# A change to a kernel

A Trainium2 kernel in raw Bass. Each change is traced through the code before it is run; then its result is given, and at the end why.

## The inputs

From the reference program:

~~~python
D_MODEL = 1024
BATCH = 1
SEQ = 128
DEPTH = 2
DEC_BATCH = 1
DEC_SEQ = 256
PAST_LEN = 128
GRID_W = 64
N_MIXERS = 2
N_DIFF = (DEPTH + 1) // 2
N_MLA = DEPTH // 2
N_MOD = 9
D_FF = 2816
DIFF_HEADS = 8
DIFF_HD = 64
DIFF_VD = 2 * DIFF_HD
MLA_HEADS = 16
MLA_NOPE = 64
MLA_ROPE = 32
MLA_QK = MLA_NOPE + MLA_ROPE
MLA_VD = 64
Q_RANK = 768
KV_RANK = 256
ROPE_THETA = 10000.0
EPS = 1e-6
Q_BLOCK = 128
DIFF_SCALE = DIFF_HD ** -0.5
MLA_SCALE = MLA_QK ** -0.5
kernel_name = "diffmla_macaron_adaln_prefix_step"
~~~

The reference program's inputs, by name, type and shape:

~~~text
x_prompt: float32 [1, 128, 1024]
x_sample: float32 [1, 256, 1024]
c: float32 [1, 1024]
cache_diff_k: float32 [1, 1, 128, 8, 2, 64]
cache_diff_v: float32 [1, 1, 128, 8, 128]
cache_mla_ckv: float32 [1, 1, 128, 256]
cache_mla_kpe: float32 [1, 1, 128, 32]
c_ctx: float32 [1024]
w_mod: float32 [2, 1024, 9216]
b_mod: float32 [2, 9216]
norm_g: float32 [2, 3, 1024]
ffn_w_in: float32 [2, 2, 1024, 5632]
ffn_w_out: float32 [2, 2, 2816, 1024]
diff_w_qkv: float32 [1, 1024, 3072]
diff_q_norm: float32 [1, 64]
diff_k_norm: float32 [1, 64]
diff_lambda: float32 [1, 4, 64]
diff_subln: float32 [1, 128]
diff_w_o: float32 [1, 1024, 1024]
mla_w_down: float32 [1, 1024, 1056]
mla_q_a_norm: float32 [1, 768]
mla_kv_a_norm: float32 [1, 256]
mla_w_q_up: float32 [1, 768, 1536]
mla_w_kv_up: float32 [1, 256, 2048]
mla_q_norm: float32 [1, 96]
mla_k_norm: float32 [1, 96]
mla_w_o: float32 [1, 1024, 1024]
~~~

## The kernel

This version passes the check below. Parts that the changes do not touch are left out, as marked.

~~~python
import math
from contextlib import ExitStack
import concourse.bass as bass
from concourse import mybir
import numpy as np
F32 = mybir.dt.float32
F32R = mybir.dt.float32r
ALU = mybir.AluOpType
ACT = mybir.ActivationFunctionType
AX = mybir.AxisListType
D = 1024
FF = 2816
P = 128
# ... lines 14 to 19 stand in the diff
NB = T // P
EPS = 1e-6
DEPTH = 2
DIFF_HEADS, DIFF_HD, DIFF_VD = 8, 64, 128
MLA_HEADS, NOPE, ROPE, MLA_VD = 16, 64, 32, 64
QK = NOPE + ROPE
Q_RANK, KV_RANK = 768, 256
DIFF_SCALE = DIFF_HD ** -0.5
MLA_SCALE = QK ** -0.5
LAM_INIT = 0.8 - 0.6 * math.exp(-0.3 * 0)
ROW = 512
_ORDER = [("in", 0, KF, 16 * P), ("out", 0, 2 * KD, 11 * P), ("qkv", 0, 12, 4 * ROW), ("wo", 0, 4, 16 * P),
          ("in", 1, KF, 16 * P), ("out", 1, 2 * KD, 11 * P), ("in", 2, KF, 16 * P), ("out", 2, 2 * KD, 11 * P),
          ("down", 0, 4, 4 * ROW), ("qup", 0, 8, 3 * T), ("kvup", 0, 2, 4 * ROW), ("wo", 1, 4, 16 * P),
          ("in", 3, KF, 16 * P), ("out", 3, 2 * KD, 11 * P)]
PHASE = {}
_n = 0
for _name, _i, _count, _width in _ORDER:
    PHASE[_name, _i] = (_n, _count, _width)
    _n += _count
PANELS = _n
# ... lines 41 to 51 stand in the diff
        for ph, count in (("in", KF), ("out", 2 * KD)):
            for j in range(count):
                if (ph, g, j) == (name, f, m):
                    return n
# ... lines 56 to 60 left out
for _f in range(3):
    for _name, _count in (("in", KF), ("out", 2 * KD)):
        for _m in range(_count):
            _u = mods_before(_name, _f, _m)
            for _q in range(_u, _u + mod_units(_name, _f, _m)):
                MOD_AT[FIRST_MODS + _q // 2] = PHASE[_name, _f][0] + _m
def build_step(nc, d, o):
    ctx = ExitStack()
    with ctx:
        def sem(name):
            return ctx.enter_context(nc.semaphore(name))
# ... lines 72 to 79 stand in the diff
        w_lo = sb("w_lo", [P, SLOTS, 16 * P], F32R)
        hf = sb("hf", [P, 4, T])
        sg, prod = hf[:, 0:2, :], hf[:, 2:4, :]
        t1, t2 = (hf[:].rearrange("p a t -> p (a t)")[:, at:at + 512].rearrange("p (g e) -> p g e", g=8)
# ... lines 84 to 89 stand in the diff
        bmod = sb("bmod", [P, DEPTH * 72, 2])
        norm_g = sb("norm_g", [P, 6, KD, 2])
        gmul = sb("gmul", [P, KD, 2])
        gres = sb("gres", [P, KD, 2])
        ones = sb("ones", [P, P])
# ... lines 95 to 107 left out
        gm = sb("gm", [P, 2, QK])
# ... lines 109 to 116 left out
        kpw_hi = sb("kpw_hi", [P, KD, ROPE], F32R)
        kpw_lo = sb("kpw_lo", [P, KD, ROPE], F32R)
        early = ExitStack()
        cond = sb("cond", [P, 2, D], where=early)
# ... lines 121 to 131 stand in the diff
            dqT = sb("dqT", [P, DIFF_HEADS, T], where=part)
            dkT = sb("dkT", [P, DIFF_HEADS, 4 * P], where=part)
            with ExitStack() as part2:
                qn = sb("qn", [P, NB, D], where=part2)
                kn = sb("kn", [P, 4, D], where=part2)
                sq3 = sb("sq3", [P, NB, ROW], where=part2)
            with ExitStack() as part2:
# ... lines 139 to 181 left out
        squares_all = wm[:].rearrange("p a b -> p (a b)")[:, 0:KD * T].rearrange("p (k t) -> p k t", k=KD)
        ps = ctx.enter_context(nc.psum_tensor("ps", [P, 8, ROW], F32))
# ... lines 184 to 191 left out
        w_loaded = [sem(f"w_loaded{i}") for i in range(SLOTS)]
        w_hi_done = sem("w_hi_done")
        w_lo_done = sem("w_lo_done")
        panel_used = sem("panel_used")
        wmf_loaded = [sem(f"wmf_loaded{i}") for i in range(FIRST_MODS)]
        wm_loaded = [sem(f"wm_loaded{i}") for i in range(WM_SLOTS)]
# ... lines 198 to 206 left out
        var_ready = sem("var_ready")
        rstd_ready = sem("rstd_ready")
        bc_ready = sem("bc_ready")
        h_tmp = sem("h_tmp")
        h_lat = sem("h_lat")
        h_ctx = sem("h_ctx")
# ... lines 213 to 218 stand in the diff
        g_ready = sem("g_ready")
        lam_step = sem("lam_step")
        lam_exp = sem("lam_exp")
        dve = sem("dve")
# ... lines 223 to 285 left out
        def src_of(name, i):
            arr = d[{"in": "w_in", "out": "w_out", "qkv": "w_qkv", "wo": "w_o", "down": "w_down",
                     "qup": "w_qup", "kvup": "w_kvup"}[name]]
            return arr[i] if name in ("in", "out", "wo") else arr
# ... lines 290 to 295 stand in the diff
            if t < 12:
                return mqT[:, 4 * (t // 3):4 * (t // 3) + 4, (t % 3) * P:(t % 3 + 1) * P]
            g, slot = divmod(t - 12, 4)
            return mkT[0:QK, 4 * g:4 * g + 4, slot * P:(slot + 1) * P]
# ... lines 300 to 309 left out
        def h_val(n, k):
            return KD * n + k + 1
# ... lines 312 to 315 left out
        def _(sp):
            def load(n, name, i, at):
                slot, width = n % SLOTS, PHASE[name, i][2]
                if n >= SLOTS:
                    sp.wait_ge(panel_used, n - SLOTS + 1)
                sp.dma_start(w_raw[:, slot, 0:width], src_of(name, i)[at]).then_inc(w_loaded[slot], 16)
            def load_mod(q):
                j = q - FIRST_MODS
                if j >= WM_SLOTS:
                    sp.wait_ge(mod_step, 2 * (q - WM_SLOTS + 1))
                sp.dma_start(wm[:, j % WM_SLOTS, :], d["w_mod"][q]).then_inc(wm_loaded[j % WM_SLOTS], 16)
# ... lines 327 to 355 left out
        def _(pool):
            nc.gpsimd.memset(ident[:], 0.0).then_inc(pool_consts, 1)
            nc.gpsimd.memset(ones[:], 1.0).then_inc(pool_consts, 1)
# ... lines 359 to 361 left out
            def norm(n):
                pool.wait_ge(var_ready, n + 1)
                nc.gpsimd.tensor_tensor(rstd[:], var[:], nhalf[:, 0:NB], ALU.pow).then_inc(rstd_ready, 1)
# ... lines 365 to 367 left out
            for h in range(DIFF_HEADS + 1):
                if h < DIFF_HEADS:
# ... lines 370 to 375 left out
                    nc.gpsimd.tensor_tensor(onrm[:, h % 2], oraw[:, h % 2],
                                            orin[:, h % 2, :].unsqueeze(2).to_broadcast([P, NB, DIFF_VD]),
                                            ALU.mult).then_inc(on_done, 1)
                if h >= 1:
                    pool.wait_ge(oT_hi, h)
                    nc.gpsimd.tensor_tensor(h_lo[:, h - 1, :], otf[:, (h - 1) % 2, :],
                                            h_hi[:, h - 1, :].bitcast(F32), ALU.subtract).then_inc(oT_lo, 1)
# ... lines 383 to 388 left out
            for j in range(KD):
                pool.wait_ge(cT_hi, j + 1)
                src = hf[:, j % 4, :] if j < 6 else ckvf[:, j - 6, :]
                nc.gpsimd.tensor_tensor(h_lo[:, j, :], src, h_hi[:, j, :].bitcast(F32),
                                        ALU.subtract).then_inc(cT_lo, 1)
            norm(5)
        @block.scalar
        def _(act):
            def high(n):
                name, i, width = PANEL[n]
                slot = n % SLOTS
                act.wait_ge(w_loaded[slot], 16 * (n // SLOTS + 1))
                if n >= SLOTS:
                    act.wait_ge(panel_used, n - SLOTS + 1)
                nc.scalar.activation(w_hi[:, slot, 0:width], w_raw[:, slot, 0:width], ACT.Copy).then_inc(w_hi_done, 1)
            def high_of(name, i, k):
# ... lines 405 to 416 stand in the diff
                    latents(n, k, gmul[:, k, 1:2], modc[:, shift + k, 1:2])
                    h_high(n, k)
                    if n == 0 and k < SLOTS:
# ... lines 420 to 453 stand in the diff
                    act.wait_ge(nm_ready, u + 1)
                    for j, (qb, at, slots) in enumerate(pieces(u)):
                        cols = slice(at, at + len(slots) * P)
                        for c in range(2):
                            n = 2 * j + c
                            nc.scalar.activation(e[:, u % 3, c, cols], ps[:, 2 * (u % 3) + c, cols], ACT.Exp,
                                                 bias=nm[:, u % 3, n:n + 1], scale=DIFF_SCALE,
                                                 accum_out=rs[:, u % 3, n:n + 1]).then_inc(exp_done, 1)
                act.wait_ge(dve_consts, 1)
                for c in range(6):
# ... lines 464 to 474 left out
                    act.wait_ge(panel_used, base + 2 * c + 2)
                    if c < 4:
# ... lines 477 to 480 left out
                        nc.scalar.activation(rms[:, 0:24], ssq[:, 0:24], ACT.Sqrt, bias=epsc[:, 0:1],
                                             scale=1.0 / DIFF_HD).then_inc(rms_done, 1)
                    else:
                        for blk in range(NB):
                            nc.scalar.activation(v_all[:, 1 + blk, (c - 4) * ROW:(c - 3) * ROW], ps[:, b0 + blk, :],
                                                 ACT.Copy).then_inc(v_done, 1)
# ... lines 487 to 493 left out
                def evac_aT(u):
# ... lines 495 to 498 left out
                    nc.scalar.activation(aT[:, u % 2, 0:n], ps[:, 6, 0:n], ACT.Copy).then_inc(at_done, 1)
# ... lines 500 to 504 left out
                def out_head(h):
                    act.wait_ge(oT_f, h + 1)
                    nc.scalar.activation(h_hi[:, h, :], otf[:, h % 2, :], ACT.Copy).then_inc(oT_hi, 1)
# ... lines 508 to 520 left out
            def mla():
# ... lines 522 to 540 left out
                for c in range(4):
# ... lines 542 to 547 left out
                    nc.scalar.activation(rms[:, 0:12], ssq[:, 0:12], ACT.Sqrt, bias=epsc[:, 0:1],
                                         scale=1.0 / QK).then_inc(mrms_done, 1)
# ... lines 550 to 565 left out
                def key_roots(half):
                    act.wait_ge(mred_done, 5 + half)
                    nc.scalar.activation(rms[:, 0:32], ssq[:, 0:32], ACT.Sqrt, bias=epsc[:, 0:1],
                                         scale=1.0 / QK).then_inc(mrms_done, 1)
# ... lines 570 to 582 left out
                def exps(u):
                    act.wait_ge(mnm_ready, u + 1)
                    for j, (qb, at, slots) in enumerate(pieces(u)):
                        cols = slice(at, at + len(slots) * P)
                        nc.scalar.activation(me[:, u % 3, cols], ps[:, u % 4, cols], ACT.Exp,
                                             bias=nm[:, u % 3, j:j + 1], scale=MLA_SCALE,
                                             accum_out=rs[:, u % 3, j:j + 1]).then_inc(mexp_done, 1)
                def evac_aT(u):
# ... lines 591 to 594 left out
                    nc.scalar.activation(maT[:, u % 2, 0:n], ps[:, 4 + u % 2, 0:n], ACT.Copy).then_inc(mat_done, 1)
# ... lines 596 to 611 left out
            nc.scalar.activation(cond[:], cond[:], ACT.Silu).then_inc(cond_ready, 1)
            act.wait_ge(x_in, 16)
            nc.scalar.activation(squares_all, x[:], ACT.Square).then_inc(x_squared, 1)
            norm(0, 0, 0)
            ffn_in(0)
            ffn_out(0)
            act.wait_ge(panel_used, PHASE["qkv", 0][0])
            act.wait_ge(mod_step, 2 * FIRST_MODS + mods_before("in", 1, 0))
            act.dma_start(kn[:, 0, :], d["cache_k"]).then_inc(diff_in, 16)
# ... lines 621 to 632 stand in the diff
            act.dma_start(cck[:], d["cache_ckv"]).then_inc(mla_in, 16)
# ... lines 634 to 642 stand in the diff
            nc.vector.memset(epsc[:], EPS).then_inc(dve_consts, 1)
            nc.vector.memset(nhalf[:], -0.5).then_inc(dve_consts, 1)
            def low(n):
                width = PANEL[n][2]
                slot = n % SLOTS
                v.wait_ge(w_hi_done, n + 1)
                nc.vector.tensor_tensor(w_lo[:, slot, 0:width], w_raw[:, slot, 0:width],
                                        w_hi[:, slot, 0:width].bitcast(F32), ALU.subtract).then_inc(w_lo_done, 1)
            def low_of(name, i, k):
                low(PHASE[name, i][0] + k)
            def mod_half(q, s, panel, loaded, before):
# ... lines 654 to 657 left out
                nc.vector.scalar_tensor_tensor(mod_prod[:] if s == 0 else panel, panel, 1.0, cond[:, s, :],
                                               ALU.mult, ALU.mult,
                                               accum_out=modc[:, q, s:s + 1]).then_inc(mod_step, 1)
# ... lines 661 to 667 left out
            def gain(ins):
                gain_count[0] += 1
                ins.then_inc(gains, 1)
                v.wait_ge(gains, gain_count[0])
            def one_plus_scale(layer, part, ks):
                scale = 72 * layer + 24 * part + 8
                gain(nc.vector.scalar_tensor_tensor(gmul[:, ks], modc[:, scale + ks.start:scale + ks.stop, :], 1.0,
                                                    norm_g[:, 3 * layer + part, ks], ALU.add, ALU.mult))
            def norm_gains(layer, part):
                shift = 72 * layer + 24 * part
                v.wait_ge(mod_step, 2 * (shift + 16))
                gain(nc.vector.tensor_tensor(modc[:, shift:shift + 16, :], modc[:, shift:shift + 16, :],
                                             bmod[:, shift:shift + 16, :], ALU.add))
                one_plus_scale(layer, part, slice(0, KD))
            def residual_gains(layer, part, factor):
                gate = 72 * layer + 24 * part + 16
                v.wait_ge(mod_step, 2 * (gate + 8))
                gain(nc.vector.tensor_tensor(modc[:, gate:gate + 8, :], modc[:, gate:gate + 8, :],
                                             bmod[:, gate:gate + 8, :], ALU.add))
# ... lines 687 to 704 stand in the diff
                v.wait_ge(small_in, 32)
                after = {2: (0,), 3: (1, 2, 3), 4: (4,), 5: (5,), 6: (6,), 7: (7,)}
                for k in range(KD):
                    for s, q in enumerate((KD + k, k)):
# ... lines 709 to 711 left out
                    for q in (KD + k, k):
                        gain(nc.vector.tensor_tensor(modc[:, q, :], modc[:, q, :], bmod[:, q, :], ALU.add))
# ... lines 714 to 721 left out
                    if 3 <= k < 3 + SLOTS:
                        low(k - 3)
                h_low(0, KD - 1)
            def norm(n, layer, part):
                shift = 72 * layer + 24 * part
                invert(n)
                for k in range(KD):
                    scaled(n, k)
                    if k:
                        h_low(n, k - 1)
                    context(n, k, shift)
# ... lines 733 to 738 stand in the diff
                    v.wait_ge(sq_added, (rb // KD) * (KD - 1) + k - 1)
                nc.vector.tensor_tensor(sqacc[:], sqacc[:], square[:], ALU.add).then_inc(sq_added, 1)
            def update(k, bank):
                for s, seg in SEGS:
# ... lines 743 to 799 stand in the diff
                ins.then_inc(dve, 1)
                v.wait_ge(dve, count[0])
            def rope(X, groups, half, off, blk):
                r = 4 * half
                cos = ropes[:, 0, blk, off:off + r].unsqueeze(1).to_broadcast([P, groups, r])
# ... lines 805 to 809 left out
                nc.vector.tensor_tensor(a1, X, cos, ALU.mult)
                for h in range(2):
                    sh = sin[:, :, h, :].unsqueeze(1).to_broadcast([P, groups, 2, half])
                    ins = nc.vector.tensor_tensor(B4[:, :, :, h, :], X4[:, :, :, 1 - h, :], sh, ALU.mult)
                step(ins)
                step(nc.vector.tensor_tensor(X, a1, b1, ALU.add))
            def diff():
                for c in range(4):
# ... lines 818 to 821 left out
                    nc.vector.tensor_reduce(ssq[:, 0:24].rearrange("p (b g) -> p b g", b=NB),
                                            sq3[:].rearrange("p b (g e) -> p b g e", g=8), AX.X,
                                            ALU.add).then_inc(red_done, 1)
# ... lines 825 to 827 left out
                    for b in range(NB):
                        t8 = to[:, b, :].rearrange("p (g e) -> p g e", g=8)
                        nc.vector.tensor_tensor(t8, ps[:, b0 + b, :].rearrange("p (g e) -> p g e", g=8),
                                                rinv[:, 8 * b:8 * b + 8].unsqueeze(2).to_broadcast([P, 8, DIFF_HD]),
                                                ALU.mult).then_inc(*((proj_free, 1) if b == 2 else (dve, 1)))
# ... lines 833 to 836 left out
                    for b in range(NB):
                        t8 = to[:, b, :].rearrange("p (g e) -> p g e", g=8)
                        g8 = gq[:, is_k, :].unsqueeze(1).to_broadcast([P, 8, DIFF_HD])
                        ins = nc.vector.tensor_tensor(t8, t8, g8, ALU.mult)
# ... lines 841 to 854 left out
                def top(u):
                    v.wait_ge(s_ready, u + 1)
                    for j, (qb, at, slots) in enumerate(pieces(u)):
                        ins = nc.vector.tensor_reduce(mx[:, u % 3, 2 * j:2 * j + 2],
# ... lines 859 to 864 left out
                def mix(u):
# ... lines 866 to 871 left out
                    for j, (qb, at, slots) in enumerate(pieces(u)):
                        cols = slice(at, at + len(slots) * P)
                        ins = nc.vector.tensor_scalar(a2[:, cols], e[:, u % 3, 1, cols], ri2[:, u % 3, j:j + 1],
# ... lines 875 to 878 left out
                    for j, (qb, at, slots) in enumerate(pieces(u)):
                        cols = slice(at, at + len(slots) * P)
                        ins = nc.vector.scalar_tensor_tensor(a[:, u % 2, cols], e[:, u % 3, 0, cols],
# ... lines 882 to 919 left out
            def square_latent(n):
                lo, hi = ((0, ROW), (ROW, Q_RANK), (Q_RANK, D))[n]
                if n < 2:
                    v.wait_ge(cn_done, n + 1)
                for b in range(NB):
                    src = cn[:, b, lo:hi]
                    ins = nc.vector.scalar_tensor_tensor(msq3[:, b, lo % ROW:lo % ROW + hi - lo], src, 1.0, src,
                                                         ALU.mult, ALU.mult, accum_out=dss[:, b, n:n + 1])
                step(ins)
            def mla():
# ... lines 930 to 970 left out
                for c in range(4):
# ... lines 972 to 979 left out
                    for b in range(NB):
                        t4 = mqn[:, b, c * T:(c + 1) * T].rearrange("p (g e) -> p g e", g=4)
                        ins = nc.vector.tensor_tensor(t4, ps[:, b0 + b, 0:T].rearrange("p (g e) -> p g e", g=4),
# ... lines 983 to 988 left out
                    for b in range(NB):
                        t4 = mqn[:, b, c * T:(c + 1) * T].rearrange("p (g e) -> p g e", g=4)
                        ins = nc.vector.tensor_tensor(t4, t4, gm[:, 0, :].unsqueeze(1).to_broadcast([P, 4, QK]),
# ... lines 992 to 997 left out
                for half in range(2):
# ... lines 999 to 1009 left out
                    for b in range(4):
                        ins = nc.vector.tensor_tensor(mkn[:, half, b, :, 0:NOPE],
# ... lines 1012 to 1019 left out
                    for b in range(4):
                        ins = nc.vector.tensor_tensor(mkn[:, half, b, :, 0:NOPE], mkn[:, half, b, :, 0:NOPE],
# ... lines 1022 to 1028 left out
                def top(u):
                    v.wait_ge(ms_ready, u + 1)
                    for j, (qb, at, slots) in enumerate(pieces(u)):
                        ins = nc.vector.tensor_reduce(mx[:, u % 3, j:j + 1], ps[:, u % 4, at:at + len(slots) * P],
# ... lines 1033 to 1035 left out
                    nc.vector.tensor_scalar(nm[:, u % 3, 0:n], mx[:, u % 3, 0:n], -MLA_SCALE, None,
                                            ALU.mult).then_inc(mnm_ready, 1)
# ... lines 1038 to 1043 left out
                def scale(u):
# ... lines 1045 to 1049 left out
                    for j, (qb, at, slots) in enumerate(pieces(u)):
                        cols = slice(at, at + len(slots) * P)
                        ins = nc.vector.tensor_scalar(ma[:, u % 2, cols], me[:, u % 3, cols],
                                                      ri[:, u % 3, j:j + 1], None, ALU.mult)
                    ins.then_inc(ma_done, 1)
                for u in range(U + 2):
# ... lines 1056 to 1063 left out
                    if u >= 5 and u % 4 == 1:
                        pr = u // 4 - 1
                        bank = 6 + pr % 2
                        v.wait_ge(mpv_ready, 4 * pr + 4)
                        nc.vector.tensor_copy(h_hi[:, pr, :], ps[:, bank, 0:T]).then_inc(mo_hi, 1)
                        v.wait_ge(mo_hi, pr + 1)
                        nc.vector.tensor_tensor(h_lo[:, pr, :], ps[:, bank, 0:T],
                                                h_hi[:, pr, :].bitcast(F32), ALU.subtract).then_inc(mo_lo, 1)
            first_norm()
            v.wait_ge(params_in, 112)
            nc.vector.tensor_tensor(lamt[:], lamp[:, 0::2, :], lamp[:, 1::2, :], ALU.mult).then_inc(lam_step, 1)
            v.wait_ge(lam_step, 1)
            nc.vector.tensor_reduce(lams[:], lamt[:], AX.X, ALU.add).then_inc(lam_step, 1)
            nc.vector.tensor_copy(kpw_hi[:], kpw[:]).then_inc(kpw_done, 1)
            v.wait_ge(kpw_done, 1)
            nc.vector.tensor_tensor(kpw_lo[:], kpw[:], kpw_hi[:].bitcast(F32), ALU.subtract).then_inc(kpw_done, 1)
            ffn_in(0)
# ... lines 1081 to 1098 stand in the diff
            def mm3(out, l_hi, l_lo, r_hi, r_lo, first, last):
# ... lines 1100 to 1145 stand in the diff
                base = PHASE["out", f][0]
                rb = RES_BASE["out", f]
                kh = KF // 2
                for dc in range(KD):
                    if dc >= 2:
                        pe.wait_ge(x_done, rb + dc - 1)
                    for half in range(2):
                        n = base + 2 * dc + half
                        pe.wait_ge(w_lo_done, n + 1)
                        for k in range(kh):
                            if dc == 0 and (k == 0 or half and k == kh - 1):
                                pe.wait_ge(g_ready, KF * f + (kh if not half else KF - 1 if k == 0 else KF))
                            mm = mm3(ps[:, 6 + dc % 2, 0:T], *w_tile(n % SLOTS, k), g_hi[:, kh * half + k, :],
                                     g_lo[:, kh * half + k, :], half == 0 and k == 0, half == 1 and k == kh - 1)
                        mm.then_inc(panel_used, 1)
            def wo(layer, parts, before=None):
                base = PHASE["wo", layer][0]
                rb = RES_BASE["wo", layer]
                for j in range(4):
                    n = base + j
                    pe.wait_ge(w_lo_done, n + 1)
                    if j >= 2:
                        pe.wait_ge(x_done, rb + 2 * (j - 2) + 2)
                    if j % 2 == 0:
                        for k in range(KD):
                            if before is not None and j == 0:
                                before(k)
                            if j == 0:
                                pe.wait_ge(parts, k + 1)
                            for b in range(2):
                                mm = mm3(ps[:, 4 + b, 0:T], *w_tile(n % SLOTS, KD * b + k), h_hi[:, k, :],
                                         h_lo[:, k, :], k == 0, k == KD - 1)
                        mm.then_inc(panel_used, 1)
                    else:
                        for b in range(2):
                            for k in range(KD):
                                mm = mm3(ps[:, 2 + b, 0:T], *w_tile(n % SLOTS, KD * b + k), h_hi[:, k, :],
                                         h_lo[:, k, :], k == 0, k == KD - 1)
                            mm.then_inc(out_ready if b == 0 else panel_used, 1)
# ... lines 1185 to 1194 left out
            def diff():
                base = PHASE["qkv", 0][0]
                def half(c, kh):
                    n = base + 2 * c + kh
                    pe.wait_ge(w_lo_done, n + 1)
# ... lines 1200 to 1288 left out
            def mla():
# ... lines 1290 to 1380 left out
                pe.sem_inc(panel_used, 1)
# ... lines 1382 to 1431 left out
            pe.wait_ge(pool_consts, 3)
            norm(0)
            ffn_in(0, 0)
            ffn_out(0)
# ... lines 1436 to 1451 stand in the diff
    out = np.zeros((2, 2, P, 64 + ROPE), np.float32)
    tok = np.arange(256)
    for off, r in ((0, 64), (64, ROPE)):
        half = r // 4
# ... lines 1456 to 1516 left out
~~~

## The check

Each version is built for the chip and then run in the instruction-level simulator with its race detector on. The run must end, and the outputs must be finite and agree with the reference within bounds. A version can fail by a data race, a semaphore race, a deadlock, NaN or inf, wrong values, a read of memory that it has not written, or a refusal by the build. The simulator fills memory that was never written with NaN and refuses most reads of bytes that still belong to an earlier tile.

## Change 1, to the kernel above

~~~diff
--- before.py
+++ after.py
@@ -14,6 +14,7 @@
 KD = D // P
 KF = FF // P
 T = 384
+TX = T + 4
 LAT = slice(0, 256)
 CTX = slice(256, 384)
 SEGS = ((0, CTX), (1, LAT))
@@ -41,11 +42,11 @@
 SLOTS = 3
 MODS = DEPTH * 9 * KD
 FIRST_MODS = 2 * KD
-WM_SLOTS = 6
+WM_SLOTS = 5
 def mod_units(name, f, m):
     if name == "in":
-        return {0: 3, 1: 3 if m < 6 else 2, 2: 2, 3: 0}[f]
-    return 2 if f < 3 else 0
+        return {0: 3, 1: 3 if m > 2 else 0, 2: 3 if m > 2 else 0, 3: 0}[f]
+    return {0: 2, 1: 1, 2: 2 if m < 14 else 0, 3: 0}[f]
 def mods_before(name, f, m):
     n = 0
     for g in range(4):
@@ -72,8 +73,9 @@
         def sb(name, shape, dt=F32, where=ctx):
             return where.enter_context(nc.sbuf_tensor(name, shape, dt))
         x = sb("x", [P, KD, T])
-        h_hi = sb("h_hi", [P, KD, T], F32R)
-        h_lo = sb("h_lo", [P, KD, T], F32R)
+        hx_hi = sb("hx_hi", [P, KD, TX], F32R)
+        hx_lo = sb("hx_lo", [P, KD, TX], F32R)
+        h_hi, h_lo = hx_hi[:, :, 0:T], hx_lo[:, :, 0:T]
         w_hi = sb("w_hi", [P, SLOTS, 16 * P], F32R)
         with ExitStack() as part:
             w_raw = sb("w_raw", [P, SLOTS, 16 * P], where=part)
@@ -84,6 +86,7 @@
                   for at in (0, 2 * T))
         sqacc = sb("sqacc", [P, T])
         square = sb("square", [P, T])
+        wshift = sb("wshift", [P, 2, 4])
         var = sb("var", [P, NB])
         rstd = sb("rstd", [P, NB])
         modc = sb("modc", [P, DEPTH * 72, 2])
@@ -121,11 +124,16 @@
         ffn = ExitStack()
         wm = sb("wm", [P, WM_SLOTS, D], where=ffn)
         mod_prod = sb("mod_prod", [P, D], where=ffn)
+        hn = sb("hn", [P, 3, T], where=ffn)
         with ExitStack() as part:
             wm_first = sb("wm_first", [P, FIRST_MODS, D], where=part)
         with ExitStack() as part:
             g_hi = sb("g_hi", [P, KF, T], F32R, part)
             g_lo = sb("g_lo", [P, KF, T], F32R, part)
+        with ExitStack() as part:
+            sb("below_xg", [P, 3, T], where=part)
+            xg_hi = sb("xg_hi", [P, KD, TX], F32R, part)
+            xg_lo = sb("xg_lo", [P, KD, TX], F32R, part)
         ffn.close()
         with ExitStack() as part:
             v_all = sb("v_all", [P, 4, D], where=part)
@@ -213,6 +221,12 @@
         h_hi_done = sem("h_hi_done")
         h_lo_done = sem("h_lo_done")
         gains = sem("gains")
+        shift_ready = sem("shift_ready")
+        xg_hi_done = sem("xg_hi_done")
+        xg_lo_done = sem("xg_lo_done")
+        xg_used = sem("xg_used")
+        rb_ready = sem("rb_ready")
+        scaled_out = sem("scaled_out")
         silu_done = sem("silu_done")
         prod_ready = sem("prod_ready")
         g_hi_done = sem("g_hi_done")
@@ -290,6 +304,15 @@
         norms = [("in", 0), ("qkv", 0), ("in", 1), ("in", 2), ("down", 0), ("in", 3)]
         ffns = [("in", i) for i in range(4)]
         residuals = [("out", 0), ("wo", 0), ("out", 1), ("out", 2), ("wo", 1), ("out", 3)]
+        DEFER = {2: 0, 3: 1, 5: 2}
+        def xg_of(n):
+            return (hx_hi, hx_lo) if n == 3 else (xg_hi, xg_lo)
+        def xg_val(n, k):
+            return KD * DEFER[n] + k + 1
+        def temp(n, k):
+            return hn[:, k % 3, :] if n in DEFER else hf[:, k % 4, :]
+        def bank_pair(m):
+            return (0, 4, 2)[m % 3]
         RES_BASE = {ph: KD * n for n, ph in enumerate(residuals)}
         C_BANK = (0, 1, 2, 6, 7, 3, 6, 7)
         def mdst(t):
@@ -405,12 +428,16 @@
                 high(PHASE[name, i][0] + k)
             def latents(n, k, gm, shift):
                 act.wait_ge(h_tmp, KD * n + k + 1)
-                nc.scalar.activation(hf[:, k % 4, LAT], hf[:, k % 4, LAT], ACT.Identity, bias=shift,
+                nc.scalar.activation(temp(n, k)[:, LAT], temp(n, k)[:, LAT], ACT.Identity, bias=shift,
                                      scale=gm).then_inc(h_lat, 1)
+            def contexts(n, k, gm, shift):
+                act.wait_ge(h_tmp, KD * n + k + 1)
+                nc.scalar.activation(temp(n, k)[:, CTX], temp(n, k)[:, CTX], ACT.Identity, bias=shift,
+                                     scale=gm).then_inc(h_ctx, 1)
             def h_high(n, k):
                 act.wait_ge(h_lat, KD * n + k + 1)
                 act.wait_ge(h_ctx, KD * n + k + 1)
-                nc.scalar.activation(h_hi[:, k, :], hf[:, k % 4, :], ACT.Copy).then_inc(h_hi_done, 1)
+                nc.scalar.activation(h_hi[:, k, :], temp(n, k), ACT.Copy).then_inc(h_hi_done, 1)
             def norm(n, layer, part):
                 shift = 72 * layer + 24 * part
                 for k in range(KD):
@@ -420,34 +447,71 @@
                         high(k)
                     elif n > 0 and k == 4:
                         high_of(*norms[n], 2)
+            def xg_high(n, k):
+                act.wait_ge(shift_ready, 2 * DEFER[n] + 1)
+                for s, seg in SEGS:
+                    ins = nc.scalar.activation(xg_of(n)[0][:, k, seg], x[:, k, seg], ACT.Copy, scale=gmul[:, k, s:s + 1])
+                ins.then_inc(xg_hi_done, 1)
+            def late_norm(f, n, layer, part):
+                shift = 72 * layer + 24 * part
+                base = PHASE["in", f][0]
+                high(base + 2)
+                act.wait_ge(bc_ready, n + 1)
+                nc.scalar.activation(sqacc[:], ps[:, 6, 0:T], ACT.Copy).then_inc(rb_ready, 1)
+                for k in range(KD):
+                    latents(n, k, gmul[:, k, 1:2], modc[:, shift + k, 1:2])
+                    contexts(n, k, gmul[:, k, 0:1], modc[:, shift + k, 0:1])
+                    if n == 3:
+                        if k < KD - 1:
+                            act.wait_ge(xg_used, k + 1)
+                        else:
+                            act.wait_ge(panel_used, base + 2)
+                    h_high(n, k)
+                    if k == 5:
+                        high(base + 3)
+                for m in range(2):
+                    act.wait_ge(scaled_out, 2 * DEFER[n] + m + 1)
+                    for s, seg in SEGS:
+                        ins = nc.scalar.activation(sg[:, m, seg], sg[:, m, seg], ACT.Silu, bias=wshift[:, m, s:s + 1])
+                    ins.then_inc(silu_done, 1)
+                for m in range(2):
+                    act.wait_ge(prod_ready, KF * f + m + 1)
+                    nc.scalar.activation(g_hi[:, m, :], prod[:, m, :], ACT.Copy).then_inc(g_hi_done, 1)
             def squares(rb, k):
                 act.wait_ge(x_done, rb + k + 1)
                 if k > 1:
                     act.wait_ge(sq_added, (rb // KD) * (KD - 1) + k - 1)
                 nc.scalar.activation(square[:] if k else sqacc[:], x[:, k, :], ACT.Square).then_inc(x_squared, 1)
-            def ffn_in(f):
+            def ffn_in(f, start=0):
                 base = PHASE["in", f][0]
-                for m in range(KF):
+                for m in range(start, KF):
                     if m > 0:
                         high(base + m + 2)
                     act.wait_ge(panel_used, base + m + 1)
-                    nc.scalar.activation(sg[:, m % 2, :], ps[:, 2 * (m % 3), 0:T], ACT.Silu).then_inc(silu_done, 1)
+                    nc.scalar.activation(sg[:, m % 2, :], ps[:, bank_pair(m), 0:T], ACT.Silu).then_inc(silu_done, 1)
                     act.wait_ge(prod_ready, KF * f + m + 1)
                     nc.scalar.activation(g_hi[:, m, :], prod[:, m % 2, :], ACT.Copy).then_inc(g_hi_done, 1)
-            def ffn_out(f):
+            def ffn_out(f, late=None):
                 base = PHASE["out", f][0]
                 for j in range(2 * KD):
-                    if base + j + 2 < PANELS:
+                    if base + j + 2 < PANELS and j < 2 * KD - 1:
                         high(base + j + 2)
                     if j % 2 and f < 3:
                         squares(RES_BASE["out", f], j // 2)
-            def wo(l):
+                        if late:
+                            xg_high(late, j // 2)
+                if base + 2 * KD + 1 < PANELS:
+                    high(base + 2 * KD + 1)
+            def wo(l, late):
                 base = PHASE["wo", l][0]
                 for j in range(4):
-                    if j:
+                    if 0 < j < 3:
                         high(base + j + 2)
                     for k in (2 * j, 2 * j + 1):
                         squares(RES_BASE["wo", l], k)
+                        xg_high(late, k)
+                        if k == 6:
+                            high(base + j + 2)
             def diff():
                 U = 2 * DIFF_HEADS
                 def exps(u):
@@ -621,12 +685,12 @@
             act.dma_start(v_all[:, 0, :], d["cache_v"]).then_inc(diff_in, 16)
             norm(1, 0, 1)
             diff()
-            wo(0)
-            norm(2, 0, 2)
-            ffn_in(1)
-            ffn_out(1)
-            norm(3, 1, 0)
-            ffn_in(2)
+            wo(0, 2)
+            late_norm(1, 2, 0, 2)
+            ffn_in(1, 2)
+            ffn_out(1, 3)
+            late_norm(2, 3, 1, 0)
+            ffn_in(2, 2)
             ffn_out(2)
             act.wait_ge(panel_used, PHASE["down", 0][0])
             act.wait_ge(mod_step, 2 * MODS)
@@ -634,9 +698,9 @@
             act.dma_start(kpe[:, 0, :], d["cache_kpe"]).then_inc(mla_in, 16)
             norm(4, 1, 1)
             mla()
-            wo(1)
-            norm(5, 1, 2)
-            ffn_in(3)
+            wo(1, 5)
+            late_norm(3, 5, 1, 2)
+            ffn_in(3, 2)
             ffn_out(3)
         @block.vector
         def _(v):
@@ -687,18 +751,25 @@
                 gain(nc.vector.tensor_scalar(gres[:], modc[:, gate:gate + 8, :], factor, None, ALU.mult))
             def invert(n):
                 v.wait_ge(ss_ready, n + 1)
-                nc.vector.tensor_scalar(var[:], ps[:, 6, 0:NB], 1.0 / D, EPS, ALU.mult, ALU.add).then_inc(var_ready, 1)
+                nc.vector.tensor_scalar(var[:], ps[:, 6, T:T + NB], 1.0 / D, EPS, ALU.mult, ALU.add).then_inc(var_ready, 1)
             def scaled(n, k):
+                if n in DEFER:
+                    if k == 0:
+                        v.wait_ge(rb_ready, DEFER[n] + 1)
+                    elif k >= 3:
+                        v.wait_ge(h_lo_done, h_val(n, k - 3))
+                    nc.vector.tensor_tensor(temp(n, k), x[:, k, :], sqacc[:], ALU.mult).then_inc(h_tmp, 1)
+                    return
                 if k == 0:
                     v.wait_ge(bc_ready, n + 1)
-                nc.vector.tensor_tensor(hf[:, k % 4, :], x[:, k, :], ps[:, 4, 0:T], ALU.mult).then_inc(h_tmp, 1)
+                nc.vector.tensor_tensor(temp(n, k), x[:, k, :], ps[:, 6, 0:T], ALU.mult).then_inc(h_tmp, 1)
             def context(n, k, shift):
                 v.wait_ge(h_tmp, KD * n + k + 1)
                 nc.vector.tensor_scalar(hf[:, k % 4, CTX], hf[:, k % 4, CTX], gmul[:, k, 0:1],
                                         modc[:, shift + k, 0:1], ALU.mult, ALU.add).then_inc(h_ctx, 1)
             def h_low(n, k):
                 v.wait_ge(h_hi_done, KD * n + k + 1)
-                nc.vector.tensor_tensor(h_lo[:, k, :], hf[:, k % 4, :], h_hi[:, k, :].bitcast(F32),
+                nc.vector.tensor_tensor(h_lo[:, k, :], temp(n, k), h_hi[:, k, :].bitcast(F32),
                                         ALU.subtract).then_inc(h_lo_done, 1)
             def first_norm():
                 v.wait_ge(cond_ready, 1)
@@ -733,6 +804,51 @@
                     if k == 5:
                         low_of(*norms[n], 2)
                 h_low(n, KD - 1)
+            def shift_columns(n, layer, part):
+                shift = 72 * layer + 24 * part
+                hi, lo = xg_of(n)
+                nc.vector.tensor_copy(hi[:, :, T:T + 2], modc[:, shift:shift + KD, :]).then_inc(shift_ready, 1)
+                v.wait_ge(shift_ready, 2 * DEFER[n] + 1)
+                nc.vector.tensor_tensor(lo[:, :, T:T + 2], modc[:, shift:shift + KD, :],
+                                        hi[:, :, T:T + 2].bitcast(F32), ALU.subtract).then_inc(shift_ready, 1)
+            def xg_low(n, k):
+                hi, lo = xg_of(n)
+                v.wait_ge(xg_hi_done, xg_val(n, k))
+                for s, seg in SEGS:
+                    ins = nc.vector.scalar_tensor_tensor(lo[:, k, seg], x[:, k, seg], gmul[:, k, s:s + 1],
+                                                         hi[:, k, seg].bitcast(F32), ALU.mult, ALU.subtract)
+                ins.then_inc(xg_lo_done, 1)
+            def scale_out(f, n, m):
+                bank = bank_pair(m)
+                v.wait_ge(panel_used, PHASE["in", f][0] + m + 1)
+                for half in range(2):
+                    nc.vector.tensor_copy(wshift[:, m, 2 * half:2 * half + 2], ps[:, bank + half, T:T + 2])
+                nc.vector.tensor_tensor(sg[:, m, :], ps[:, bank, 0:T], sqacc[:], ALU.mult)
+                nc.vector.tensor_tensor(prod[:, m, :], ps[:, bank + 1, 0:T], sqacc[:], ALU.mult).then_inc(scaled_out, 1)
+            def late_norm(f, n, layer, part):
+                base = PHASE["in", f][0]
+                low(base + 2)
+                invert(n)
+                for k in range(KD):
+                    scaled(n, k)
+                    if k:
+                        h_low(n, k - 1)
+                    if k == 3:
+                        scale_out(f, n, 0)
+                h_low(n, KD - 1)
+                scale_out(f, n, 1)
+                low(base + 3)
+                for m in range(2):
+                    v.wait_ge(silu_done, KF * f + m + 1)
+                    for s, seg in SEGS:
+                        ins = nc.vector.scalar_tensor_tensor(prod[:, m, seg], prod[:, m, seg],
+                                                             wshift[:, m, 2 + s:3 + s], sg[:, m, seg],
+                                                             ALU.add, ALU.mult)
+                    ins.then_inc(prod_ready, 1)
+                for m in range(2):
+                    v.wait_ge(g_hi_done, KF * f + m + 1)
+                    nc.vector.tensor_tensor(g_lo[:, m, :], prod[:, m, :], g_hi[:, m, :].bitcast(F32),
+                                            ALU.subtract).then_inc(g_ready, 1)
             def add_square(rb, k):
                 v.wait_ge(x_squared, 1 + rb + k + 1)
                 if k > 1:
@@ -743,57 +859,72 @@
                     ins = nc.vector.scalar_tensor_tensor(x[:, k, seg], ps[:, bank, seg], gres[:, k, s:s + 1],
                                                          x[:, k, seg], ALU.mult, ALU.add)
                 ins.then_inc(x_done, 1)
-            def ffn_in(f):
+            def ffn_in(f, start=0):
                 base = PHASE["in", f][0]
-                for m in range(KF):
-                    if m > 0:
+                for m in range(start, KF):
+                    if m > start:
                         low(base + m + 2)
                     units = mod_units("in", f, m)
                     mod_units_now(units // 2)
                     v.wait_ge(panel_used, base + m + 1)
                     v.wait_ge(silu_done, KF * f + m + 1)
-                    nc.vector.tensor_tensor(prod[:, m % 2, :], ps[:, 2 * (m % 3) + 1, 0:T], sg[:, m % 2, :],
+                    if start and m < start + 2:
+                        v.wait_ge(g_ready, KF * f + m - 1)
+                    nc.vector.tensor_tensor(prod[:, m % 2, :], ps[:, bank_pair(m) + 1, 0:T], sg[:, m % 2, :],
                                             ALU.mult).then_inc(prod_ready, 1)
                     mod_units_now(units - units // 2)
                     v.wait_ge(g_hi_done, KF * f + m + 1)
                     nc.vector.tensor_tensor(g_lo[:, m, :], prod[:, m % 2, :], g_hi[:, m, :].bitcast(F32),
                                             ALU.subtract).then_inc(g_ready, 1)
-            def ffn_out(f, layer, part, after):
+            def ffn_out(f, layer, part, after, late=None):
                 base, rb = PHASE["out", f][0], RES_BASE["out", f]
                 for j in range(2 * KD):
                     k = j // 2
-                    if base + j + 2 < PANELS:
-                        low(base + j + 2)
                     mod_units_now(mod_units("out", f, j))
                     if j == 0:
                         residual_gains(layer, part, 0.5)
+                        if after:
+                            norm_gains(*after)
+                        if late:
+                            shift_columns(late, *after)
+                    if j % 2 == 0 and after:
+                        if k > 1:
+                            add_square(rb, k - 1)
+                        if late and k:
+                            xg_low(late, k - 1)
                     if j % 2:
-                        if after and k > 1:
-                            add_square(rb, k - 1)
-                        if after and k == KD - 1:
-                            norm_gains(*after)
                         v.wait_ge(panel_used, base + j + 1)
                         update(k, 6 + k % 2)
+                    if base + j + 2 < PANELS and j < 2 * KD - 1:
+                        low(base + j + 2)
                 if after:
                     add_square(rb, KD - 1)
-            def wo(l, after):
+                if late:
+                    xg_low(late, KD - 1)
+                if base + 2 * KD + 1 < PANELS:
+                    low(base + 2 * KD + 1)
+            def wo(l, after, late):
                 base, rb = PHASE["wo", l][0], RES_BASE["wo", l]
                 residual_gains(l, 1, 1.0)
+                norm_gains(*after)
+                shift_columns(late, *after)
                 for j in range(4):
-                    if j:
-                        low(base + j + 2)
-                    if j == 3:
-                        norm_gains(*after)
                     for b in range(2):
                         k = 2 * j + b
                         if k > 1:
                             add_square(rb, k - 1)
+                        if k:
+                            xg_low(late, k - 1)
                         if j % 2 and b == 0:
                             v.wait_ge(out_ready, 2 * l + j // 2 + 1)
                         else:
                             v.wait_ge(panel_used, base + j + 1)
                         update(k, (2 if j % 2 else 4) + b)
+                    if 0 < j < 3:
+                        low(base + j + 2)
                 add_square(rb, KD - 1)
+                xg_low(late, KD - 1)
+                low(base + 5)
             count = [0]
             def step(ins):
                 count[0] += 1
@@ -1081,18 +1212,18 @@
             ffn_out(0, 0, 0, (0, 1))
             norm(1, 0, 1)
             diff()
-            wo(0, (0, 2))
-            norm(2, 0, 2)
-            ffn_in(1)
-            ffn_out(1, 0, 2, (1, 0))
-            norm(3, 1, 0)
-            ffn_in(2)
+            wo(0, (0, 2), 2)
+            late_norm(1, 2, 0, 2)
+            ffn_in(1, 2)
+            ffn_out(1, 0, 2, (1, 0), 3)
+            late_norm(2, 3, 1, 0)
+            ffn_in(2, 2)
             ffn_out(2, 1, 0, (1, 1))
             norm(4, 1, 1)
             mla()
-            wo(1, (1, 2))
-            norm(5, 1, 2)
-            ffn_in(3)
+            wo(1, (1, 2), 5)
+            late_norm(3, 5, 1, 2)
+            ffn_in(3, 2)
             ffn_out(3, 1, 2, None)
         @block.tensor
         def _(pe):
@@ -1100,46 +1231,79 @@
                 nc.tensor.matmul(out, l_hi, r_hi, start=first, stop=False)
                 nc.tensor.matmul(out, l_hi, r_lo, start=False, stop=False)
                 return nc.tensor.matmul(out, l_lo, r_hi, start=False, stop=last)
-            def norm(n):
+            def sum_squares(n):
                 if n == 0:
                     pe.wait_ge(x_squared, 1)
                     for b in range(NB):
                         for k in range(KD):
-                            mm = nc.tensor.matmul(ps[:, 6, b:b + 1], squares_all[:, k, b * P:(b + 1) * P],
+                            mm = nc.tensor.matmul(ps[:, 6, T + b:T + b + 1], squares_all[:, k, b * P:(b + 1) * P],
                                                   ones[:, 0:1], start=k == 0, stop=k == KD - 1)
                 else:
                     pe.wait_ge(sq_added, (KD - 1) * n)
                     for b in range(NB):
-                        mm = nc.tensor.matmul(ps[:, 6, b:b + 1], sqacc[:, b * P:(b + 1) * P], ones[:, 0:1],
+                        mm = nc.tensor.matmul(ps[:, 6, T + b:T + b + 1], sqacc[:, b * P:(b + 1) * P], ones[:, 0:1],
                                               start=True, stop=True)
                 mm.then_inc(ss_ready, 1)
+            def broadcast(n):
                 pe.wait_ge(rstd_ready, n + 1)
                 for b in range(NB):
-                    mm = nc.tensor.matmul(ps[:, 4, b * P:(b + 1) * P], rstd[:, b:b + 1].to_broadcast([P, P]),
+                    mm = nc.tensor.matmul(ps[:, 6, b * P:(b + 1) * P], rstd[:, b:b + 1].to_broadcast([P, P]),
                                           ident[:], start=True, stop=True)
                 mm.then_inc(bc_ready, 1)
+            def norm(n):
+                sum_squares(n)
+                broadcast(n)
             def w_tile(slot, t, n=P):
                 return w_hi[:, slot, t * n:(t + 1) * n], w_lo[:, slot, t * n:(t + 1) * n]
             def ffn_in(f, n):
                 base = PHASE["in", f][0]
                 def part(m, k):
                     for half in range(2):
-                        mm = mm3(ps[:, 2 * (m % 3) + half, 0:T], *w_tile((base + m) % SLOTS, KD * half + k),
+                        mm = mm3(ps[:, bank_pair(m) + half, 0:T], *w_tile((base + m) % SLOTS, KD * half + k),
                                  h_hi[:, k, :], h_lo[:, k, :], k == 0, k == KD - 1)
                     return mm
-                for k in range(KD):
-                    pe.wait_ge(h_lo_done, h_val(n, k))
-                    for m in range(2):
+                def early(m, k):
+                    hi, lo = xg_of(n)
+                    for half in range(2):
+                        mm = mm3(ps[:, bank_pair(m) + half, 0:T + 2], *w_tile((base + m) % SLOTS, KD * half + k),
+                                 hi[:, k, 0:T + 2], lo[:, k, 0:T + 2], k == 0, k == KD - 1)
+                    return mm
+                if n in DEFER:
+                    pe.wait_ge(w_lo_done, base + 1)
+                    for k in range(KD - 1):
+                        if k == KD - 2:
+                            sum_squares(n)
+                        pe.wait_ge(xg_lo_done, xg_val(n, k))
+                        early(0, k)
+                    pe.wait_ge(w_lo_done, base + 2)
+                    for k in range(KD):
+                        mm = early(1, k)
+                        if k < KD - 1 and n == 3:
+                            mm.then_inc(xg_used, 1)
                         if k == 0:
-                            pe.wait_ge(w_lo_done, base + m + 1)
-                        mm = part(m, k)
-                        if k == KD - 1:
-                            mm.then_inc(panel_used, 1)
+                            broadcast(n)
+                        elif k == 1:
+                            pe.wait_ge(xg_lo_done, xg_val(n, KD - 1))
+                            early(0, KD - 1).then_inc(panel_used, 1)
+                    mm.then_inc(panel_used, 1)
+                else:
+                    for k in range(KD):
+                        pe.wait_ge(h_lo_done, h_val(n, k))
+                        for m in range(2):
+                            if k == 0:
+                                pe.wait_ge(w_lo_done, base + m + 1)
+                            mm = part(m, k)
+                            if k == KD - 1:
+                                mm.then_inc(panel_used, 1)
                 for m in range(2, KF):
                     pe.wait_ge(w_lo_done, base + m + 1)
-                    if m >= 3:
+                    if n in DEFER and m in (3, 4):
+                        pe.wait_ge(scaled_out, 2 * DEFER[n] + m - 2)
+                    elif m >= 3:
                         pe.wait_ge(prod_ready, KF * f + m - 2)
                     for k in range(KD):
+                        if n in DEFER and m == 2:
+                            pe.wait_ge(h_lo_done, h_val(n, k))
                         mm = part(m, k)
                     mm.then_inc(panel_used, 1)
             def ffn_out(f):
@@ -1436,16 +1600,13 @@
             norm(1)
             last_turns = diff()
             wo(0, oT_lo, last_turns)
-            norm(2)
             ffn_in(1, 2)
             ffn_out(1)
-            norm(3)
             ffn_in(2, 3)
             ffn_out(2)
             norm(4)
             mla()
             wo(1, mo_lo)
-            norm(5)
             ffn_in(3, 5)
             ffn_out(3)
 def rope_table():
~~~

### Trace

1. Hunks in order.
 - Constants: `TX = T + 4` = 388. `WM_SLOTS` goes 6 to 5, and `mod_units` is redistributed.
 - SBUF: `hx_hi/hx_lo` widen h by 4 columns. `wshift`, `hn`, `below_xg`, `xg_hi` and `xg_lo` are new, the last two aliasing the g area.
 - Semaphores `shift_ready`, `xg_hi_done`, `xg_lo_done`, `xg_used`, `rb_ready`, `scaled_out`.
 - Helpers `DEFER`, `temp`, and `bank_pair` with banks (0,4,2).
 - Scalar: `contexts`, `xg_high`, `late_norm`; new `start` in `ffn_in`; moved `high` calls.
 - Vector: variance now read from bank 6 columns 384:387. `shift_columns`, `xg_low`, `scale_out` and `late_norm` are new. `ffn_in` gains `start`, and `low` calls move in `ffn_out` and `wo`.
 - Tensor: `norm` splits into `sum_squares` and `broadcast`, both in bank 6. `early` products run on unnormalised x. `norm(2)`, `norm(3)` and `norm(5)` move inside `ffn_in`.

2. Mod units. Needed: 2*(144-16) = 256. Given: in0 22*3=66, out0 32, in1 19*3=57, out1 16, in2 57, out2 28; the sum is 256. Added to the 32 first steps, `mod_step` is 130 after out0. `norm_gains(0,2)` in `wo(0)` needs 2*(48+16)=128, so it is met. `norm_gains(1,0)` at out1, j=0 needs 176 and has 130+57+1=188. `norm_gains(1,1)` needs 224 and has 203+57+2=262. All close.

3. Overlays. `xg_hi` starts 3*384*4 = 4608 bytes above the g base, exactly at `g_hi[:, 3]`. It and `xg_lo` take 2*8*388*4 = 24832 bytes and end at 29440, below `g_lo` at 22*1536 = 33792. Can g m=0..2 hit xg? No, `g_hi` 0..2 end at 4608. `g_hi[3]` follows `panel_used` base+4, after all xg reads. For n=3 the g area is live during `ffn_out(1)`, so `xg_of` uses hx; this closes. In `wo`, `shift_columns` writes xg at the start, over attention buffers. Which of these is still read then stands in omitted lines, so this stays open.

4. Overwriting hx for n=3. `h_high(3, k)` waits `xg_used` >= k+1, incremented by `early(1, k)`, which follows `early(0, k)` for k<7. For k=7 it waits `panel_used` base+2, incremented by the last early product. The Trainium skill states that matmuls start and complete in program order. Closed.

5. Bank use. Early m=0 takes banks 0,1, m=1 takes 4,5, m=2 takes 2,3. `sum_squares` writes bank 6 after `sq_added` >= 7n, which follows the last bank 6 update. `broadcast` writes columns 0:384 after `rstd_ready`, thus after `invert` read. Scalar copies bank 6 to `sqacc` after `bc_ready`, and vector waits `rb_ready`. PE m=3,4 wait `scaled_out` for banks 0,1 and 4,5; m=5 waits `prod_ready` KF*f+3 for banks 2,3. An output of 386 fp32 columns fits a bank. Closed.

6. Panel pipeline, scalar side, f=1 with base b. The end of `wo` did `high` to b+1 (wo base+4, then +5). `late_norm` does b+2 and b+3. `ffn_in(1, 2)` has `if m > 0: high(base + m + 2)`: m=2 gives b+4, m=3 gives b+5, up to b+23. No panel is missed.

7. Panel pipeline, vector side. `wo` ends with `low(base + 5)` = b+1. `late_norm` does `low(base + 2)` and `low(base + 3)`. `ffn_in(1, 2)` has `if m > start: low(base + m + 2)`. At m=2, 2 > 2 is false and nothing is done. At m=3 the call is `low(b+5)`. Is `low(b+4)` anywhere else? `late_norm` stops at b+3, and `ffn_out` starts at its own base+2. With start=0 the skipped m=0 matched the base+2 done in `norm`; here the counterpart b+4 is done nowhere. So `w_lo` for panel b+4 is never written, and `w_lo_done` stays one short after f=1, two after f=2, and would be three after f=3.

8. Effect with one missing. PE at panel b+4 waits `w_lo_done` >= b+5. Increments up to b+3 give b+4, and `low(b+5)` gives b+5. PE goes on, reading slot (b+4)%3, which still holds the low parts of panel b+1: finite, but the wrong correction. From then on panel n waits in effect for `low(n+1)`. That needs `high(n+1)`, hence `panel_used` >= n-1, which holds. In `ffn_out`, `low(base+j+2)` comes after the update for odd j; panel base+j needs the one from iteration j-1, so PE proceeds. No race arises: `low(n)` needs `w_hi_done` n+1, which implies `panel_used` n-2 and so a free slot.

9. In-between phases, f=2 (base c). Panel c+1 needs `low(c+2)`, first in `late_norm`, before `invert`; fine. Panel c+2 needs `low(c+3)`, done after `scale_out(f, n, 1)`, which waits only for panel c+1; fine. Then `low(c+4)` is skipped, and panel n needs `low(n+2)`. Panel c+3 needs `low(c+5)`, vector iteration m=3, entered after panel c+2; fine. Panel c+4 needs `low(c+6)` at m=4, with `high(c+6)` waiting `panel_used` c+4; fine.

10. `ffn_out(2)`, base o, two missing. Panel o+0: PE waits `w_lo_done` o+1, reached only by `low(o+2)` at j=0, where j is even and nothing waits for this panel. `high(o+2)` needs `panel_used` o, which is met. Panel o+1: PE waits o+2, reached only by `low(o+3)`. Vector at j=1 first executes `v.wait_ge(panel_used, base + j + 1)` = o+2, that is panel o+1 finished, and only then `low(o+3)`. PE waits for vector and vector for PE. No other printed code increments either semaphore there. This is a cycle on every schedule.

11. Other added instructions. `scale_out` puts its increment on the last of four vector instructions on a FIFO engine, and Silu waits `scaled_out`. `sg` and `prod` in hf are free because deferred temporaries are in `hn`. `hn[k%3]` is reused after `h_lo_done` of k-3. These close.

12. Weighing. The missing `low(base + 4)` is certain. It first leaves stale low weights, which surface only in an output comparison, and the run cannot reach its end, stopping at the second panel of `ffn_out(2)`. The open overlay in step 3 could race earlier, but no printed line shows it. The forecast is a hang.

Verdict before the run: it deadlocks (chance of passing: 3 in 100).

### Result

The version read memory that it had not written, or went out of bounds.

~~~text
RuntimeError: Attempt to read data for sbuf tensor w_lo (id: 11) accessed memory that's potentially conflicting with
  - w_raw (line 74, 
~~~

## Trying a fix

Step 7 found it: `low(base + 4)` is missing after each `late_norm`. The message, cut after `w_raw (line 74,`, fits because `w_lo` reuses the bytes of the closed `w_raw`, so the unconverted slot holds raw weights. Restoring `m > 0` supplies the call where scalar calls `high(base + 4)`.

~~~diff
--- before.py
+++ after.py
@@ -863,5 +863,5 @@
                 base = PHASE["in", f][0]
                 for m in range(start, KF):
-                    if m > start:
+                    if m > 0:
                         low(base + m + 2)
                     units = mod_units("in", f, m)
~~~

With `m > 0`, `ffn_in(f, 2)` converts base+4 at m=2 and every later panel once, so `w_lo_done` again matches the panel number and the wait cycle in `ffn_out(2)` goes too. `high(base + 4)` needs only `panel_used` base+2, already reached. The remaining risk is a fault hidden so far: the xg overlay over attention buffers in `wo(1)`, or the mod loads with five slots, both resting on left-out lines. A pass is more likely than not. Chance of passing: 72 in 100.

The patched version passed the check.

The run confirms that the restored call ends the refused read and lets the program end with right values; the patched version was not run on a chip. The patch cures the fault and gives up nothing of the change. The forecast's "needs only `panel_used` base+2" is false: `high` also waits with `act.wait_ge(w_loaded[slot], 16 * (n // SLOTS + 1))`. Its two named risks were guesses at left-out lines, and the check reported neither.

## Why change 1 failed

The rule is the check's ban on reading bytes that belong to another tile. Before the change each panel's `low(n)` turned its slot into low parts in place, and its own increment released the tensor engine. Here the increment of `low(b+5)` released panel b+4 instead. By the code a chip would be harmed too: the third product of `mm3` would take whole raw weights in place of the small correction (not run).

The trace in hindsight. Step 7 found the missing call. Step 8 went wrong: it said the slot "still holds the low parts of panel b+1: finite, but the wrong correction", taking `w_lo` for separate storage. The printed `w_raw = sb("w_raw", [P, SLOTS, 16 * P], where=part)` and, after its block, `w_lo = sb("w_lo", [P, SLOTS, 16 * P], F32R)` point to shared bytes, and `load` refills the slot once `panel_used` reaches b+2. Step 3 tested overlays only for g, xg and the attention buffers. Step 12 then wrongly let the bad weights surface only in an output comparison, although the check refuses such a read.

The cycle of step 10 recounts correctly: with two increments missing, panel o+1 needs `low(o+3)`, which stands after the vector engine's wait for that same panel. It lies in `ffn_out(2)`, behind the first panel that lacks its call, in `ffn_in(1, 2)`, so the forecast of a hang named a later effect of the same omission. The patched version lacks the cycle, since no increment is missing.

To carry over. When a loop's start moves and a per-slot conversion is skipped, look up what shares the destination's bytes before calling the old contents stale but finite; with an in-place conversion, the reader meets the source tensor's data.
